# A change to a kernel

A Trainium2 kernel in raw Bass. Each change is traced through the code before it is run; then its result is given, and at the end why.

## The inputs

From the reference program:

~~~python
D_MODEL = 1024
BATCH = 1
SEQ = 512
DEPTH = 1
DEC_BATCH = 8
DEC_SEQ = 8
PAST_LEN = 1024
PAGE_SIZE = 128
GLA_HEADS = 4
GLA_DK = 64
GLA_DV = 128
GLA_GATE_RANK = 16
GLA_TAU = 16.0
GLA_CHUNK = 64
NSA_HEADS = 8
NSA_KV_HEADS = 2
NSA_GROUP = NSA_HEADS // NSA_KV_HEADS
NSA_HD = 64
CMP_LEN = 32
CMP_STRIDE = 16
SEL_BLOCK = 64
N_SEL = 8
WINDOW = 512
NSA_QBLOCK = 128
N_EXPERTS = 32
TOP_K = 4
D_EXPERT = 1024
SWIGLU_LIMIT = 7.0
SWIGLU_ALPHA = 1.702
MOE_BLOCK = 128
RMS_EPS = 1e-6
NEG_INF = -1e30
FORCE_SCORE = 1e4
GLA_QK_WIDTH = GLA_HEADS * GLA_DK
GLA_WIDTH = GLA_HEADS * GLA_DV
NSA_WIDTH = NSA_HEADS * NSA_HD
NSA_KV_WIDTH = 2 * NSA_KV_HEADS * NSA_HD
IN_SPLITS = (GLA_QK_WIDTH, GLA_QK_WIDTH, GLA_WIDTH, GLA_WIDTH, GLA_GATE_RANK,
             NSA_WIDTH, NSA_KV_WIDTH, NSA_KV_WIDTH, NSA_KV_WIDTH, 3 * NSA_HEADS)
D_IN = sum(IN_SPLITS)
MIX_WIDTH = GLA_WIDTH + NSA_WIDTH
kernel_name = "hymba_gla_nsa_moe_adaln_step"
~~~

The reference program's inputs, by name, type and shape:

~~~text
x_prompt: float32 [1, 512, 1024]
x_sample: float32 [8, 8, 1024]
c_prompt: float32 [1, 1024]
c_sample: float32 [8, 1024]
cache_cmp: float32 [1, 80, 128, 2, 2, 64]
cache_sel: float32 [1, 80, 128, 2, 2, 64]
state_win: float32 [1, 8, 512, 2, 2, 64]
state_gla: float32 [1, 8, 4, 64, 128]
page_table: int32 [8, 8]
w_ada: float32 [1, 1024, 6144]
b_ada: float32 [1, 6144]
g_mix: float32 [1, 1024]
g_ffn: float32 [1, 1024]
w_in: float32 [1, 1024, 2856]
w_a2: float32 [1, 16, 256]
b_a: float32 [1, 256]
g_gla: float32 [1, 128]
phi_pe: float32 [1, 2, 32, 64]
phi_w: float32 [1, 2, 2048, 64]
w_out: float32 [1, 1024, 1024]
w_router: float32 [1, 1024, 32]
b_router: float32 [1, 32]
w_gate: float32 [1, 32, 1024, 1024]
b_gate: float32 [1, 32, 1024]
w_up: float32 [1, 32, 1024, 1024]
b_up: float32 [1, 32, 1024]
w_down: float32 [1, 32, 1024, 1024]
b_down: float32 [1, 32, 1024]
g_final: float32 [1024]
~~~

## The kernel

This version passes the check below. Parts that the changes do not touch are left out, as marked.

~~~python
from contextlib import ExitStack
import numpy as np
import concourse.bass as bass
from concourse import mybir
F32 = mybir.dt.float32
F32R = mybir.dt.float32r
BF16 = mybir.dt.bfloat16
I32 = mybir.dt.int32
U32 = mybir.dt.uint32
ALU = mybir.AluOpType
ACT = mybir.ActivationFunctionType
AX = mybir.AxisListType
P = 128
D = 1024
KT = D // P
SEQ = 512
NSEQ, TS = 8, 8
NTOK = SEQ + NSEQ * TS
TILES = [(t * P, P) for t in range(SEQ // P)] + [(SEQ, NSEQ * TS)]
NT = len(TILES)
ST = NT - 1
PAST, PAGE = 1024, 128
GH, DK, DV, GRANK, CHUNK = 4, 64, 128, 16, 64
KVH, GRP, HD = 2, 4, 64
NE, TOPK, DE = 32, 4, 1024
# ... lines 26 to 28 left out
ARENA = 53200
# ... lines 30 to 35 left out
DIN = C_NG + 3 * KVH * GRP
NCH = 6
CW = DIN // NCH
GAPS = 16
NCMP_P = SEQ // GAPS - 1
NCMP_S = PAST // GAPS - 1
NBLK_S = PAST // 64
def constants():
    p = np.arange(P)[:, None]
    cols, parts, at = {}, [], 0
    def put(name, a):
        nonlocal at
        full = np.zeros((P, a.shape[1]), np.float32)
        full[:a.shape[0]] = a
        cols[name] = (at, a.shape[1])
        parts.append(full)
        at += a.shape[1]
    c = np.arange(P)[None, :]
    put("ident", (p == c).astype(np.float32))
    s = p % 32
    put("exp_p", np.broadcast_to(s == 0, (P, P)).astype(np.float32))
    tok = np.arange(NSEQ * TS)[None, :]
    put("exp_s", (s - 1 == tok // TS).astype(np.float32))
# ... lines 59 to 62 left out
    put("eps", np.full((P, 1), EPS, np.float32))
    put("one", np.ones((P, 1), np.float32))
    n_a = at
    put("causal", np.where(c <= p, 0, NEG))
    put("gla_p", ((p // CHUNK == c // CHUNK) & (p <= c)).astype(np.float32))
    put("gla_s", ((p // TS == tok // TS) & (p <= tok)).astype(np.float32))
    b2, t8 = p // 64, p % TS
    put("same_q", ((p // 32 == c // 32) & (p % TS == c % TS)).astype(np.float32))
    put("new_keys", np.concatenate([np.where((tok // TS == 2 * i + b2) & (tok % TS <= t8), 0, NEG)
                                    for i in range(NSEQ // 2)], 1))
    put("win_old", np.where(np.arange(TS)[None, :] > t8, 0, NEG))
    blk = np.arange(NCMP_P)[None, :]
    put("cmp_p", np.concatenate([np.where(blk * GAPS + 2 * GAPS - 1 <= t * P + p, 0, NEG)
                                 for t in range(SEQ // P) for _ in range(KVH)], 1))
    put("seq_of", (p // TS == np.arange(NSEQ)[None, :]).astype(np.float32))
    n_b = at - n_a
    pos = np.arange(NTOK)[None, :]
    put("scan", np.broadcast_to(np.where(pos < SEQ, pos % CHUNK != 0, pos % TS != 0), (P, NTOK)).astype(np.float32))
    return cols, np.ascontiguousarray(np.concatenate(parts, 1), np.float32), n_a, n_b
CONST_COLS, CONST_ARRAY, N_CONST_A, N_CONST_B = constants()
class Core:
    def __init__(self, nc, ctx, io):
        self.nc, self.ctx, self.io = nc, ctx, io
        self.arena_at = (nc.sbuf_base + 31) // 32 * 32
        self.arena = ctx.enter_context(nc.sbuf_tensor("arena", [P, ARENA], F32))
# ... lines 88 to 90 left out
    def sem(self, name, carry=False):
        s = self.nc.alloc_semaphore(name=name)
        (self.carried if carry else self.sems).append(s)
        return s
# ... lines 95 to 97 left out
        self.nc.all_engine_barrier()
    def named(self, name, at, words):
        return self.nc.alloc_sbuf_tensor_at(name, [P, words], F32, offset=self.arena_at + 4 * at)
    def take(self, words):
        at = self.top
        self.top += (words + 7) // 8 * 8
        return self.arena[:, at:at + words]
    def const(self, name):
        at, n = CONST_COLS[name]
        return self.consts[:, at:at + n]
class Stack:
    def __init__(self, core, at, end, tensor=None):
        self.tensor, self.at, self.end = core.arena if tensor is None else tensor, at, end
    def take(self, words):
        at = self.at
        self.at += (words + 7) // 8 * 8
        assert self.at <= self.end, (self.at, self.end)
        return self.tensor[:, at:at + words]
def linker(engine, sem):
    count = [0]
    def link(ins):
        count[0] += 1
        ins.then_inc(sem, 1)
        engine.wait_ge(sem, count[0])
    return link
def bcast(ap, dim, n):
    shape = list(ap.shape)
    return ap.unsqueeze(dim).to_broadcast(shape[:dim] + [n] + shape[dim:])
def project(core):
    nc, io, ps = core.nc, core.io, core.psum
    mod, proj, x, consts = core.mod, core.proj, core.x, core.consts
    ident = core.const("ident")
    own = Stack(core, core.z0, ARENA)
# ... lines 131 to 149 stand in the diff
    whigh_flat = [high[:, i * CH:(i + 1) * CH] for i in range(2)]
# ... lines 151 to 163 stand in the diff
    core.s_const = s_const
    core.mod_d = nc.dram_tensor("modulation", [9, 6 * D], F32).ap()
    s_modout = core.sem("mod_out")
# ... lines 167 to 218 stand in the diff
                    act.wait_ge(s_pj, NT * (c - 1))
# ... lines 220 to 230 stand in the diff
                    act.activation(proj[0:TILES[t][1], t, c * CW:(c + 1) * CW], ps[0:TILES[t][1], 4 + i % 4, 0:CW],
                                   ACT.Copy).then_inc(s_pja, 1)
                if t == NT - 1 and c + 2 < NCH:
                    round_weights(c + 2)
# ... lines 235 to 289 stand in the diff
                    dve.tensor_copy(proj[0:TILES[t][1], t, c * CW:(c + 1) * CW],
# ... lines 291 to 351 stand in the diff
    proj, feat, mix = core.proj, core.feat, core.mix
    ident = core.const("ident")
    own = Stack(core, core.z0, core.z1)
    scan = own.take(NTOK)
    e1 = own.take(2 * NTOK).rearrange("p (j n) -> p j n", j=2)
    e2 = own.take(2 * NTOK).rearrange("p (j n) -> p j n", j=2)
    cum = own.take(2 * NTOK).rearrange("p (j n) -> p j n", j=2)
    qd = own.take(GH * NTOK).rearrange("p (h n) -> p h n", h=GH)
    kinv = own.take(2 * NTOK).rearrange("p (j n) -> p j n", j=2)
    kend = own.take(2 * NTOK).rearrange("p (j n) -> p j n", j=2)
    kt = own.take(NT * 256).rearrange("p (t n) -> p t n", t=NT)
    att = own.take(NT * GH * P).rearrange("p (t h n) -> p t h n", t=NT, h=GH)
    qdb = own.take(GH * NSEQ * 64).rearrange("p (h b n) -> p h b n", h=GH, b=NSEQ)
    st = own.take(2 * 2 * DV).rearrange("p (u j v) -> p u j v", u=2, j=2)
    ss = own.take(NSEQ * 2 * DV).rearrange("p (b j v) -> p b j v", b=NSEQ, j=2)
    kb = own.take(2 * 256).rearrange("p (u n) -> p u n", u=2)
    wa2, ba, dec, ggla = own.take(256), own.take(2), own.take(32).rearrange("p (j c) -> p j c", j=2), own.take(DV)
    sil, sq = own.take(512), own.take(512)
    r4 = own.take(2 * 4 * NT).rearrange("p (a t h) -> p a t h", a=2, t=NT)
    maskp = core.const("gla_p").bitcast(I32)
    masks = core.const("gla_s").bitcast(I32)
    s_in, s_out = core.sem("gla_in"), core.sem("gla_out")
    s_zero, s_ft, s_fa, s_fd = (core.sem(n) for n in ("gla_zeroed", "feat_ps", "feat_by_act", "feat_by_dve"))
    s_z, s_zc, s_l, s_cum, s_e, s_df, s_ke = (core.sem(n) for n in ("gate_ps", "gate_copied", "softplus", "cum_ready", "decays", "to_end", "end_decay"))
    s_qk, s_kend, s_ktp, s_kt = (core.sem(n) for n in ("qk_decayed", "kend_ready", "kt_ps", "kt_ready"))
    s_atp, s_att, s_u, s_s, s_o = (core.sem(n) for n in ("att_ps", "att_ready", "upd_ps", "state_ready", "o_ps"))
    s_kb, s_ub, s_sb = (core.sem(n) for n in ("kb_ready", "updb_ps", "stateb_ready"))
    s_osb, s_ssq, s_r4, s_er, s_mix = (core.sem(n) for n in ("o_copied", "o_sumsq", "o_rstd", "r_exp", "gla_mixed"))
    s_dve, s_act = core.sem("dve_p2"), core.sem("act_p2")
    core.s_kvout = core.sem("kv_stored")
    core.n_kvout = 0
    page_buffers(core)
    BPB = 3
    def queries(bank, t0, n, h, e):
        q = ps[64 * e:64 * e + 64, bank, :].rearrange("p (i n) -> p i n", i=4)
        return feat[64 * h:64 * h + 64, QN + e:QN + GRP:2, t0:t0 + n], q[:, 2 * h:2 * h + 2, 0:n]
    with nc.Block() as block:
        @block.sync
        def _(sp):
            sp.dma_start(scan, io["consts"][:, N_CONST_A + N_CONST_B:]).then_inc(s_in, 16)
# ... lines 392 to 394 left out
            sp.dma_start(ggla, io["g_gla"].to_broadcast([P, DV])).then_inc(s_in, 16)
# ... lines 396 to 399 left out
            for h in range(KVH):
                rows = slice(64 * h, 64 * h + 64)
                for c in range(2):
                    for u in range(2):
                        sp.dma_start(core.phi[rows, c, :, 64 * u:64 * u + 64],
                                     io["phi_w"][0, c, u * GAPS * HD:(u + 1) * GAPS * HD].rearrange("(l d) n -> d l n", d=HD)
                                     ).then_inc(core.s_phi, 16)
                sp.dma_start(core.pe_in[0:2 * CL, rows], io["phi_pe"].rearrange("a c l d -> (a c l) d")).then_inc(core.s_phi, 16)
            for o, c in ((2, C_KC), (3, C_KS), (4, C_KW)):
                sp.dma_start(io[f"out_{o}"].rearrange("a b (t p) c h d -> p (a b t) (c h d)", p=P),
                             proj[:, 0:ST, c:c + 256]).then_inc(core.s_kvout, 16)
            for o, c in ((6, C_KC), (7, C_KS)):
                sp.dma_start(io[f"out_{o}"].rearrange("a b t c h d -> (a b t) (c h d)"),
                             proj[0:64, ST, c:c + 256]).then_inc(core.s_kvout, 16)
            for b in range(NSEQ):
                sp.dma_start(io["out_8"][0, b, SEQ - TS:SEQ].rearrange("t c h d -> t (c h d)"),
                             proj[TS * b:TS * b + TS, ST, C_KW:C_KW + 256]).then_inc(core.s_kvout, 16)
            sp.dma_start(io["out_8"][0, :, 0:SEQ - TS].rearrange("b t c h d -> b (t c h d)"),
                         io["state_win"][0, :, TS:SEQ].rearrange("b t c h d -> b (t c h d)")).then_inc(core.s_kvout, 16)
# ... lines 419 to 422 left out
            sp.wait_ge(s_s, 1 + SEQ // CHUNK)
# ... lines 424 to 438 left out
        def _(pe):
            for t, (t0, n) in enumerate(TILES):
# ... lines 441 to 447 left out
                for i, src in enumerate(srcs):
                    last = pe.transpose(ps[:, base + i // 4, (i % 4) * P:(i % 4) * P + n], src, ident[0:n, 0:n])
                    if i in (3, 7):
                        last.then_inc(s_ft, 1)
                pe.transpose(ps[0:GRANK, base + 2, 2 * P:2 * P + n], pj[:, C_GA:C_GA + GRANK],
                             ident[0:n, 0:n]).then_inc(s_ft, 1)
# ... lines 454 to 511 left out
        def _(act):
            link = linker(act, s_act)
            for t, (t0, n) in enumerate(TILES):
                base = BPB * (t % 2)
                act.wait_ge(s_ft, 3 * t + 1)
                for h in range(KVH):
                    for e in range(2):
                        act.activation(*queries(base, t0, n, h, e), ACT.Copy).then_inc(s_fa, 1)
# ... lines 520 to 523 left out
            act.activation(e1, e1, ACT.Ln, bias=core.const("one")).then_inc(s_l, 1)
# ... lines 525 to 529 left out
            act.activation(e2, cum, ACT.Exp, scale=-g16).then_inc(s_e, 1)
            act.wait_ge(s_df, 1)
            act.activation(kend, kend, ACT.Exp, scale=g16).then_inc(s_ke, 1)
            for t, (t0, n) in enumerate(TILES):
                act.wait_ge(s_ktp, t + 1)
                act.activation(kt[0:n, t, :], ps[0:n, t, 0:256], ACT.Copy).then_inc(s_kt, 1)
            for t, (t0, n) in enumerate(TILES):
                if t >= 1:
                    act.wait_ge(s_mix, t)
                act.activation(sil[0:n, :], proj[0:n, t, C_GR:C_GR + 512], ACT.Exp, scale=-1.0).then_inc(s_er, 1)
                act.wait_ge(s_o, t + 1)
                act.activation(mix[0:n, t, 0:512], ps[0:n, 2 + t % 2 if t < ST else 6, :], ACT.Copy).then_inc(s_osb, 1)
                act.wait_ge(s_ssq, t + 1)
                link(act.activation(r4[0:n, 1, t, :], r4[0:n, 0, t, :], ACT.Ln, scale=1.0 / DV,
                                    bias=core.const("eps")[0:n, :]))
                act.activation(r4[0:n, 1, t, :], r4[0:n, 1, t, :], ACT.Exp, scale=-0.5).then_inc(s_r4, 1)
        @block.vector
        def _(dve):
# ... lines 548 to 566 left out
            for j in range(2):
                dve.tensor_tensor_scan(cum[:, j, :], scan, e2[:, j, :], 0.0, ALU.mult, ALU.add).then_inc(s_cum, 1)
            dve.wait_ge(s_cum, 2)
            for a, b, c in ((0, SEQ, CHUNK), (SEQ, NTOK, TS)):
                cv = cum[:, :, a:b].rearrange("p j (c n) -> p j c n", n=c)
# ... lines 572 to 575 left out
            dve.tensor_tensor(kend, kend, feat[:, GKF:GKF + 2, :], ALU.mult).then_inc(s_kend, 1)
            dve.wait_ge(s_e, 1)
            dve.wait_ge(s_zero, 3)
            for h in range(GH):
                e0 = 64 * (h % 2)
                dve.scalar_tensor_tensor(qd[e0:e0 + 64, h, :], feat[e0:e0 + 64, GQF + h // 2, :], DK ** -0.5,
                                         e1[e0:e0 + 64, h // 2, :], ALU.mult, ALU.mult).then_inc(s_qk, 1)
            dve.tensor_tensor(kinv, feat[:, GKF:GKF + 2, :], e2, ALU.mult).then_inc(s_qk, 1)
# ... lines 584 to 600 left out
            def finish_tile(t):
# ... lines 602 to 615 left out
                dve.tensor_tensor(o, o, sil[0:n, :], ALU.mult).then_inc(s_mix, 1)
# ... lines 617 to 622 left out
            for b in range(NSEQ):
                if b >= 2:
                    dve.wait_ge(s_ub, b - 1)
                dve.tensor_scalar(kb[0:64, b % 2, :], kt[0:64, ST, :], core.const("seq_of")[0:64, b:b + 1], None,
                                  ALU.mult).then_inc(s_kb, 1)
# ... lines 628 to 636 left out
SLOTS = 8
NTILE = NSEQ * PAST // (2 * PAGE)
SUBS = PAST // GAPS
def page_buffers(core):
    own = Stack(core, 0, core.z_consts)
    core.phi = own.take(2 * GAPS * P).rearrange("p (c l n) -> p c l n", c=2, l=GAPS)
    early = own.take(SLOTS // 2 * 512).rearrange("p (u n) -> p u n", u=SLOTS // 2)
    core.pages = [early[:, i, :] for i in range(SLOTS // 2)]
    core.pe_in = own.take(P)
    core.page_no = own.take(64).bitcast(I32)
    core.s_phi, core.s_pageno = (core.sem(n, carry=True) for n in ("phi_in", "page_numbers_in"))
    core.s_page = [[core.sem(f"page_in{i}_{u}", carry=True) for u in range(2)] for i in range(SLOTS)]
# ... lines 649 to 655 left out
def compress(core):
    nc, io, ps = core.nc, core.io, core.psum
    proj, ident = core.proj, core.const("ident")
    own = Stack(core, core.z0, core.z1)
    NB = NCMP_S
    core.kc = own.take((NSEQ + 1) * NB).rearrange("p (s n) -> p s n", n=NB)
    core.vc = own.take((NSEQ + 1) * P).rearrange("p (s n) -> p s n", n=P)
    kc, vc = core.kc, core.vc
    core.z_att = own.at
    phi, pe_in = core.phi, core.pe_in
    late = own.take(SLOTS // 2 * 512).rearrange("p (u n) -> p u n", u=SLOTS // 2)
    core.pages = pages = core.pages + [late[:, i, :] for i in range(SLOTS // 2)]
# ... lines 668 to 684 left out
    def evacuate(eng, n, copy):
        kind, i = ROUNDS[n]
        src = ps[:, n % 4, :]
# ... lines 688 to 692 left out
        if kind == "tile":
# ... lines 694 to 696 left out
            at = (i % (NTILE // 2)) * n0
# ... lines 698 to 702 left out
    with nc.Block() as block:
# ... lines 704 to 718 left out
        def _(pe):
# ... lines 720 to 742 left out
            def accumulate(half, upto):
                pe.wait_ge(s_tra, (upto + 1) // 2)
                pe.wait_ge(s_trd, upto // 2)
                for c in range(2):
                    for l in range(GAPS):
                        for h in range(KVH):
                            if half == 1 and l == 0:
                                pe.wait_ge(s_whole, 2 * c + h + 1)
                            rows = slice(64 * h, 64 * h + 64)
# ... lines 752 to 764 left out
        def _(act):
            def copy(o, s):
                return act.activation(o, s, ACT.Copy)
            def move_half(half):
                n = subs(half)
                for g in range(4):
# ... lines 771 to 775 left out
                    act.activation(part[to, c, 0:n], ps[of, 4 + g, 0:n], ACT.Copy).then_inc(s_part, 1)
            def finish(half):
                for c, dst in enumerate((kc, vT)):
# ... lines 779 to 784 left out
                    act.activation(out, blocks, ACT.Identity, bias=pe_bias).then_inc(s_vt if c else s_kc, 1)
                    if half == 0:
                        act.activation(dst[:, NSEQ, 0:NCMP_P], whole[:, 0, c, SUB_P:SUB_P + NCMP_P], ACT.Identity,
                                       bias=pe_bias).then_inc(s_vt if c else s_kc, 1)
# ... lines 789 to 799 left out
        def _(dve):
            def add_halves(half):
                n = subs(half)
                for g in range(4):
                    c, h = divmod(g, 2)
                    dve.wait_ge(s_part, 4 * half + g + 1)
                    rows = slice(64 * h, 64 * h + 64)
                    dve.tensor_tensor(whole[rows, half, c, 0:n - 1], ps[rows, 4 + g, h:n - 1 + h],
                                      part[rows, c, 1 - h:n - h], ALU.add).then_inc(s_whole, 1)
# ... lines 809 to 817 left out
def past_buffers(core):
    top = Stack(core, core.z1 - 4 * PAST // PAGE * 256 - 64, core.z1)
    core.table = top.take(64).bitcast(I32)
    core.sel = top.take(4 * PAST // PAGE * 256).rearrange("p (u k n) -> p u k n", u=4, k=PAST // PAGE)
    core.win = core.proj[:, 0:ST, 0:SEQ // P * 256].rearrange("p u (k n) -> p u k n", k=SEQ // P)
    core.s_table = core.sem("table2_in", carry=True)
    core.s_sel = [core.sem(f"sel_in{i}", carry=True) for i in range(4)]
    core.s_win = [core.sem(f"old_win_in{i}", carry=True) for i in range(4)]
def load_past(core, eng, b):
    cache = core.io["cache_sel"].rearrange("a n t c h d -> (a n) t (c h d)")
    old_win = core.io["state_win"].rearrange("a b (k p) c h d -> (a b) p k (c h d)", p=P)
    for k in range(PAST // PAGE):
        at = b * PAST // PAGE + k
# ... lines 831 to 833 left out
    eng.dma_start(core.win[:, b % 4, :, :], old_win[b]).then_inc(core.s_win[b % 4], 16)
def prompt_attention(core):
    nc, io, ps = core.nc, core.io, core.psum
    proj, feat, mix, ident, kc, vc = core.proj, core.feat, core.mix, core.const("ident"), core.kc, core.vc
    own = Stack(core, core.z_att, core.z1)
    core.gates = own.take(NT * 24).rearrange("p (t n) -> p t n", t=NT)
    core.identb = own.take(P // 2).bitcast(BF16)
    core.maskb = own.take((P + 256 + 8 + 8 * NCMP_P) // 2).bitcast(BF16)
    core.z_samp = own.at
# ... lines 843 to 851 left out
    tmp = own.take(6 * HD).rearrange("p (b n) -> p b n", b=6)
# ... lines 853 to 861 left out
    with nc.Block() as block:
        @block.gpsimd
        def _(pool):
            for h in range(KVH):
                rows = slice(64 * (1 - h), 64 * (1 - h) + 64)
                pool.memset(kz[rows, :, h, :], 0.0).then_inc(s_zero, 1)
                pool.memset(kzc[rows, h * NCMP_P:(h + 1) * NCMP_P], 0.0).then_inc(s_zero, 1)
# ... lines 869 to 887 left out
        def _(act):
            act.activation(gates[:, 0:ST, :], proj[:, 0:ST, C_NG:C_NG + 24], ACT.Exp, scale=-1.0)
            act.activation(gates[0:64, ST, :], proj[0:64, ST, C_NG:C_NG + 24], ACT.Exp, scale=-1.0).then_inc(s_ge, 1)
            def exps(u):
                nk = (u // GRP + 1) * P
                act.wait_ge(s_mx, u + 1)
                for h in range(KVH):
                    act.activation(pc[:, u % 2, h, :], ps[:, 4, h * NCMP_P:(h + 1) * NCMP_P], ACT.Exp, scale=SC,
                                   bias=mx[:, u % 2, h:h + 1], accum_out=su[:, u % 2, h:h + 1])
                for b in range(2):
                    for h in range(KVH):
                        last = act.activation(pp[:, u % 2, b, h, 0:nk], ps[:, 2 * b + h, 0:nk], ACT.Exp, scale=SC,
                                              bias=mx[:, u % 2, 2 + 2 * b + h:3 + 2 * b + h],
                                              accum_out=su[:, u % 2, 2 + 2 * b + h:3 + 2 * b + h])
                last.then_inc(s_p, 1)
            exps(0)
            for u in range(NU):
                mine = [k for k in range(NR * u, NR * u + NR) if k % 2 == 0]
                for i, k in enumerate(mine):
                    if i == 1 and u + 1 < NU:
                        exps(u + 1)
                    move_pT(act, k, lambda o, s: act.activation(o, s, ACT.Copy)).then_inc(s_pta, 1)
        @block.vector
        def _(dve):
            link = linker(dve, s_dve)
            dve.wait_ge(s_zero, 4)
            for h in range(KVH):
                rows = slice(64 * h, 64 * h + 64)
# ... lines 916 to 919 left out
            at = 0
# ... lines 921 to 929 left out
            def maxima(u):
# ... lines 931 to 940 left out
                dve.tensor_scalar(m, m, -SC, BIG, ALU.mult, ALU.min).then_inc(s_mx, 1)
            maxima(0)
            for u in range(NU):
# ... lines 944 to 954 left out
                cv = c.rearrange("p (b h) -> p b h", h=KVH)
# ... lines 956 to 958 left out
                dve.tensor_tensor(tmp, o, bcast(c, 2, HD), ALU.mult).then_inc(s_ou, 1)
                dve.wait_ge(s_ou, u + 1)
                dst = mix[:, t, 512:1024].rearrange("p (h g d) -> p g h d", h=KVH, g=GRP)[:, g]
# ... lines 962 to 1024 left out
def sample_attention(core):
    nc, io, ps = core.nc, core.io, core.psum
    proj, feat, mix, ident, kc, vc = core.proj, core.feat, core.mix, core.const("ident"), core.kc, core.vc
    gates, identb, maskb = core.gates, core.identb, core.maskb
    own = Stack(core, core.z_samp, core.z1 - 4 * PAST // PAGE * 256 - 64)
    sel, win, s_vin, s_win = core.sel, core.win, core.s_sel, core.s_win
# ... lines 1031 to 1060 left out
    def evacuate(eng, n, copy):
        kind, i, r = rounds[n]
        src = ps[:, T0 + n % 3, :]
        eng.wait_ge(s_tr, n + 1)
        if kind == "p":
            rows = 64 if r == 2 else P
# ... lines 1067 to 1074 left out
    with nc.Block() as block:
# ... lines 1076 to 1105 left out
        def _(act):
# ... lines 1107 to 1113 left out
            for i in range(NU):
# ... lines 1115 to 1119 left out
                act.activation(pc[:, 0:NCMP_S], pc[:, 0:NCMP_S], ACT.Exp, scale=SC, bias=mx[:, 0:1],
                               accum_out=su[:, 0:1]).then_inc(s_ec, 1)
# ... lines 1122 to 1129 left out
        def _(dve):
# ... lines 1131 to 1136 left out
            for h in range(KVH):
                rows = slice(64 * h, 64 * h + 64)
# ... lines 1139 to 1193 left out
        def _(pe):
# ... lines 1195 to 1201 left out
            def keys(i):
                for r in range(6):
# ... lines 1204 to 1211 left out
                    for k in range(4):
                        src = sel[:, b % 4, 4 * q + k, 0:P] if q < 2 else win[:, b % 4, k, 0:P]
                        last = pe.transpose(ps[:, T0 + n % 3, k * P:(k + 1) * P], src, ident)
                    last.then_inc(s_tr, 1)
            def scores(i):
# ... lines 1217 to 1222 left out
                def rows(s, bank, a, b, rhs, stop):
# ... lines 1224 to 1280 left out
def output_and_router(core):
    nc, io, ps = core.nc, core.io, core.psum
    x, mix, ident = core.x, core.mix, core.const("ident")
    own = Stack(core, core.pf, core.z1)
    core.gate2 = own.take(2 * D).rearrange("p (w n) -> p w n", w=2)
    core.blocks = own.take(NSLOT + 5).bitcast(I32)
    core.z_moe = own.at
# ... lines 1288 to 1295 left out
    gffn, br, junk = own.take(D), own.take(NE), own.take(D)
    h2 = own.take(2 * D).rearrange("p (u n) -> p u n", u=2)
    h2T = own.take(KT * P).rearrange("p (k n) -> p k n", k=KT)
    stat = own.take(2 * NT)
# ... lines 1300 to 1318 left out
    core.h2_d = nc.dram_tensor("h2_rows", [NTOK + BLK, D], F32).ap()
    core.ffn_d = nc.dram_tensor("ffn_rows", [NTOK + BLK, D], F32).ap()
    core.slot_d = nc.dram_tensor("slot_rows", [NSLOT * BLK, 2], I32).ap()
    core.bias_d = nc.dram_tensor("bias_parts", [NE, 3, 3 * D], BF16).ap()
# ... lines 1323 to 1329 left out
    s_scat, s_x = core.sem("slots_scattered"), core.sem("x_again_in")
    s_h2o = [s_hd, s_hd1]
    core.w, core.mats, core.s_w = expert_weights(core)
    with nc.Block() as block:
        @block.sync
        def _(sp):
            sp.dma_start(wout, io["w_out"].rearrange("a (p k) n -> (a p) k n", k=KT)).then_inc(s_wo, 16)
            for t, (t0, n) in enumerate(TILES):
                src = io["x_prompt"][0, t0:t0 + n, :] if t < ST else io["x_sample"].rearrange("b t d -> (b t) d")
# ... lines 1339 to 1473 left out
            dve.tensor_copy(beforeb, core.const("before"))
# ... lines 1475 to 1551 left out
QK = KT // 4
# ... lines 1553 to 1556 left out
    core.moe = Stack(core, 0, words, core.named("expert_buffers", core.z_moe, words))
# ... lines 1558 to 1566 left out
    nc, ps = core.nc, core.psum
# ... lines 1568 to 1573 left out
    own = core.moe
    ident, one = own.take(P), own.take(1)
    w, s_w = core.w, core.s_w
    bias = own.take(2 * 512 // 2).bitcast(BF16).rearrange("p (m n) -> p m n", m=2)
# ... lines 1578 to 1588 left out
    s_g, s_u, s_sig, s_a, s_atp, s_ah, s_at = (core.sem(n) for n in (
        "gate_read", "up_read", "sigmoid", "act_ready", "aT_ps", "aT_rounded", "aT_split"))
    s_y, s_yo, s_t = core.sem("down_read"), core.sem("rows_added"), core.sem("swiglu_part")
    s_tok, s_none = core.sem("tokens_taken"), core.sem("none_ready")
    s_const = core.sem("constants_in")
# ... lines 1594 to 1717 left out
            def product(m, xs, bank, before):
                for q in range(4):
                    j = 4 * m + q
                    pe.wait_ge(s_rest, before + q + 1)
                    for i in range(QK):
                        kt = QK * q + i
                        hi = [high[:, j % RING_Q, i, c * 512:(c + 1) * 512] for c in range(2)]
                        lo = [rest[:, j % RING_Q, i, c * 512:(c + 1) * 512] for c in range(2)]
                        terms = [(xs[0], hi[0], 0), (xs[0], hi[1], 1), (xs[0], lo[0], 0), (xs[0], lo[1], 1),
                                 (xs[1], hi[0], 0), (xs[1], hi[1], 1)]
                        for x, wt, c in terms:
                            last = pe.matmul(ps[:, bank + c, :], x[:, kt * P:(kt + 1) * P].bitcast(F32R), wt.bitcast(F32R),
                                             start=False, stop=(kt == KT - 1 and x is xs[1]))
                    last.then_inc(s_used, 1)
# ... lines 1732 to 1899 left out
    nc, io = core.nc, core.io
    x, gate2 = core.x, core.gate2
    own = Stack(core, core.z_moe, ARENA)
    f = own.take(NT * D).rearrange("p (t d) -> p t d", t=NT)
    junk, gfin = own.take(2 * D).rearrange("p (u d) -> p u d", u=2), own.take(D)
    out = own.take(NT * D).rearrange("p (t d) -> p t d", t=NT)
    stat = own.take(2 * NT)
    s_gf, s_one, s_x, s_rs, s_o, s_out, s_act, s_dve = (core.sem(n) for n in (
        "g_final_in", "stat_filled", "x_final", "rstd3_ready", "out_ready", "out_stored", "act_p8", "dve_p8"))
# ... lines 1909 to 1958 left out
def build(nc, io, stages=None):
    with ExitStack() as ctx:
        core = Core(nc, ctx, io)
        core.x = core.take(NT * D).rearrange("p (t d) -> p t d", t=NT)
        core.mod = core.take(3 * 512).rearrange("p (b n) -> p b n", b=3)
        core.z_consts = core.top
        core.consts = core.take(N_CONST_A + N_CONST_B)
        core.pf = core.top
        core.proj_flat = core.take(NT * DIN)
        core.proj = core.proj_flat.rearrange("p (t n) -> p t n", t=NT)
        core.z0, core.z1 = core.top, core.top + ZONE
        mixed = Stack(core, core.z1, ARENA)
        core.mix = mixed.take(NT * D).rearrange("p (t d) -> p t d", t=NT)
        core.feat = mixed.take(NF * NTOK).rearrange("p (i n) -> p i n", i=NF)
# ... lines 1973 to 1975 left out
def kernel(**inputs):
# ... lines 1977 to 1979 left out
    arrays, io = {}, {}
    for name in INPUTS:
        a = np.ascontiguousarray(inputs[name])
        arrays["in_" + name] = a
        io[name] = nc.dram_tensor("in_" + name, a.shape, mybir.dt.from_np(a.dtype), kind="ExternalInput").ap()
    arrays["consts"] = CONST_ARRAY
    io["consts"] = nc.dram_tensor("consts", CONST_ARRAY.shape, F32, kind="ExternalInput").ap()
    for i, shape in enumerate(OUTPUTS):
        io[f"out_{i}"] = nc.dram_tensor(f"out_{i}", shape, F32, kind="ExternalOutput").ap()
# ... lines 1989 to 1991 left out
~~~

## The check

Each version is built for the chip and then run in the instruction-level simulator with its race detector on. The run must end, and the outputs must be finite and agree with the reference within bounds. A version can fail by a data race, a semaphore race, a deadlock, NaN or inf, wrong values, a read of memory that it has not written, or a refusal by the build. The simulator fills memory that was never written with NaN and refuses most reads of bytes that still belong to an earlier tile.

## Change 1, to the kernel above

~~~diff
--- before.py
+++ after.py
@@ -131,19 +131,22 @@
     CH = KT * CW
     landing, low, high = (core.named(name, own.at + at * CH, n * CH)
                           for name, at, n in (("w_in_landing", 0, 3), ("w_in_low", 0, 3), ("w_in_high", 3, 2)))
-    ring = own.take(5 * CH)
+    own.take(3 * CH)
+    early = [core.arena[:, own.at + i * 4 * D:own.at + (i + 1) * 4 * D].rearrange("p (k n) -> p k n", k=2) for i in range(4)]
+    own.take(2 * CH)
     hTh, hTl = (core.named(name, own.at + i * KT * NTOK, KT * NTOK).rearrange("p (k n) -> p k n", k=KT)
                 for i, name in enumerate(("hT_high", "hT_low")))
     own.take(2 * KT * NTOK)
     tmp = own.take(2 * D).rearrange("p (a n) -> p a n", a=2)
     scT = own.take(KT * 9).rearrange("p (k n) -> p k n", k=KT)
-    stat = own.take(2 * NT)
+    shiftT, scaleT = (core.named(name, own.at + i * KT * 9, KT * 9).rearrange("p (k n) -> p k n", k=KT)
+                      for i, name in enumerate(("shift_columns", "scale_columns")))
+    own.take(2 * KT * 9)
+    gT, stat = own.take(KT), own.take(2 * NT)
     pr = core.proj_flat
-    ada = pr[:, 9 * D:13 * D].rearrange("p (a n) -> p a n", a=4)
-    junk = ring[:, 4 * CH:4 * CH + D]
-    c9, cexp, brow = pr[0:9, 0:D], pr[0:9, D:2 * D], pr[0:1, 2 * D:2 * D + 6 * D]
-    gmix = pr[:, 8 * D:9 * D]
-    piece = [ring[:, i * 6 * D:(i + 1) * 6 * D] for i in range(2)]
+    c9, cexp, junk = pr[0:9, 0:D], pr[0:9, D:2 * D], pr[:, 2 * D:3 * D]
+    hT = core.named("hT_full", core.pf + 3 * D, KT * NTOK).rearrange("p (k n) -> p k n", k=KT)
+    late = [core.arena[:, i * 2 * D:(i + 1) * 2 * D] for i in range(2)]
     wflat = [landing[:, i * CH:(i + 1) * CH] for i in range(3)]
     wchunk = [w.rearrange("p (k n) -> p k n", k=KT) for w in wflat]
     wlow_flat = [low[:, i * CH:(i + 1) * CH] for i in range(3)]
@@ -151,13 +154,20 @@
     wlow, whigh = ([w.rearrange("p (k n) -> p k n", k=KT) for w in flat] for flat in (wlow_flat, whigh_flat))
     w_ada = io["w_ada"].rearrange("a (p k) n -> (a p) k n", k=KT)
     w_in = io["w_in"].rearrange("a (p k) n -> (a p) k n", k=KT)
+    STEPS = NCH * NT
+    LATE = 2 * KT
+    place_of = {NT + 3 * q // 2: q for q in range(LATE)}
+    step_of = {q: i for i, q in place_of.items()}
+    C_PS, ADA, XT = 0, 1, 4
     s_const, s_c, s_x, s_b, s_g = (core.sem(n) for n in ("const_in", "c_in", "x_in", "b_ada_in", "g_mix_in"))
-    s_ada = [core.sem(f"ada_in{i}") for i in range(2)]
+    s_early = [core.sem(f"ada_early_in{i}") for i in range(4)]
+    s_late = [core.sem(f"ada_late_in{i}") for i in range(2)]
     s_win = [core.sem(f"win_in{i}") for i in range(3)]
-    s_adaused = core.sem("ada_used")
+    s_lateused = core.sem("ada_late_used")
     s_cexp, s_silu, s_cT, s_scT = (core.sem(n) for n in ("c_exp", "c_silu", "cT_ps", "scT_ready"))
-    s_mod, s_modcp, s_exps, s_expd = (core.sem(n) for n in ("mod_ps", "mod_ready", "expand_ps", "expand_read"))
-    s_rstd, s_h, s_hps, s_hT, s_hT2 = (core.sem(n) for n in ("rstd_ready", "h_ready", "hT_ps", "hT_by_act", "hT_by_dve"))
+    s_mod, s_modcp, s_modT, s_scaled = (core.sem(n) for n in ("mod_ps", "mod_ready", "modT_ps", "modT_ready"))
+    s_one, s_rstd, s_xn, s_xT, s_xTa, s_xTd = (core.sem(n) for n in ("sumsq_filled", "rstd_ready", "x_normed", "normedT_ps", "normedT_by_act", "normedT_by_dve"))
+    s_full, s_hh, s_hl = (core.sem(n) for n in ("modulated", "modulated_rounded", "modulated_split"))
     s_pj, s_pja, s_pjd = (core.sem(n) for n in ("proj_ps", "proj_by_act", "proj_by_dve"))
     s_wh, s_wl = core.sem("w_in_rounded"), core.sem("w_in_split")
     s_dve, s_act = core.sem("dve_p1"), core.sem("act_p1")
@@ -167,52 +177,61 @@
     with nc.Block() as block:
         @block.sync
         def _(sp):
-            sp.dma_start(core.consts, io["consts"][:, 0:N_CONST_A + N_CONST_B]).then_inc(s_const, 16)
+            def load_w_in(c):
+                if c >= 3:
+                    sp.wait_ge(s_pj, NT * (c - 2))
+                sp.dma_start(wchunk[c % 3], w_in[:, :, c * CW:(c + 1) * CW]).then_inc(s_win[c % 3], 16)
+            def load_late(q):
+                if q == 0:
+                    sp.wait_ge(s_xn, NT)
+                if q >= 2:
+                    sp.wait_ge(s_lateused, q - 1)
+                kt, b = divmod(q, 2)
+                sp.dma_start(late[q % 2], w_ada[:, kt, (1 + b) * 2 * D:(2 + b) * 2 * D]).then_inc(s_late[q % 2], 16)
             sp.dma_start(c9[0:1, :], io["c_prompt"]).then_inc(s_c, 16)
             sp.dma_start(c9[1:9, :], io["c_sample"]).then_inc(s_c, 16)
-            for kt in range(KT):
-                if kt >= 2:
-                    sp.wait_ge(s_adaused, kt - 1)
-                sp.dma_start(piece[kt % 2], w_ada[:, kt, :]).then_inc(s_ada[kt % 2], 16)
-                if kt == 0:
-                    sp.dma_start(brow, io["b_ada"]).then_inc(s_b, 16)
-                    sp.dma_start(gmix, io["g_mix"].to_broadcast([P, D])).then_inc(s_g, 16)
-                if kt == 1:
-                    for t, (t0, n) in enumerate(TILES):
-                        src = io["x_prompt"][0, t0:t0 + n, :] if t < ST else io["x_sample"].rearrange("b t d -> (b t) d")
-                        sp.dma_start(x[0:n, t, :], src).then_inc(s_x, 16)
-            for c in range(NCH):
-                if c == 0:
-                    sp.wait_ge(s_adaused, KT - 1)
-                elif c == 1:
-                    sp.wait_ge(s_mod, 1)
-                elif c >= 3:
-                    sp.wait_ge(s_pj, NT * (c - 2))
-                sp.dma_start(wchunk[c % 3], w_in[:, :, c * CW:(c + 1) * CW]).then_inc(s_win[c % 3], 16)
-            sp.wait_ge(s_modcp, 4)
+            sp.dma_start(core.consts, io["consts"][:, 0:N_CONST_A + N_CONST_B]).then_inc(s_const, 16)
+            for t, (t0, n) in enumerate(TILES):
+                src = io["x_prompt"][0, t0:t0 + n, :] if t < ST else io["x_sample"].rearrange("b t d -> (b t) d")
+                sp.dma_start(x[0:n, t, :], src).then_inc(s_x, 16)
+            for i in range(4):
+                sp.dma_start(early[i], w_ada[:, 2 * i:2 * i + 2, 0:2 * D]).then_inc(s_early[i], 16)
             for j in range(4):
-                sp.dma_start(core.mod_d.rearrange("s (b j n) -> s b j n", b=3, j=4)[:, :, j, :],
-                             mod[32 * j:32 * j + 9, :, :]).then_inc(s_modout, 16)
+                sp.dma_start(mod[32 * j:32 * j + 9, :, :], io["b_ada"].rearrange("a (b j n) -> a b j n", b=3, j=4)[:, :, j, :]
+                             .to_broadcast([9, 3, 512])).then_inc(s_b, 16)
+            sp.dma_start(gT, io["g_mix"].rearrange("a (p k) -> (a p) k", k=KT)).then_inc(s_g, 16)
+            for c in range(3):
+                load_w_in(c)
+            load_late(0)
+            load_late(1)
+            for i in range(NT, STEPS):
+                if i % NT == 0 and i // NT + 2 < NCH:
+                    load_w_in(i // NT + 2)
+                if i in place_of and place_of[i] + 2 < LATE:
+                    load_late(place_of[i] + 2)
+            sp.wait_ge(s_modcp, 8)
+            for j in range(4):
+                sp.dma_start(core.mod_d.rearrange("s (b j n) -> s b j n", b=3, j=4)[:, 1:3, j, :],
+                             mod[32 * j:32 * j + 9, 1:3, :]).then_inc(s_modout, 16)
             sp.wait_ge(s_modout, 64)
-        def h_rows(dst, t):
-            t0, n = TILES[t]
-            return dst[:, :, t0:t0 + n].rearrange("p (a k) n -> p a k n", a=2)
-        def h_banks(t):
+        def x_banks(t):
             n = TILES[t][1]
-            return ps[:, 2 * (t % 2):2 * (t % 2) + 2, 0:4 * n].rearrange("p a (k n) -> p a k n", k=4)
+            return ps[:, XT + 2 * (t % 2):XT + 2 * (t % 2) + 2, 0:4 * n].rearrange("p a (k n) -> p a k n", k=4)
         @block.scalar
         def _(act):
             link = linker(act, s_act)
             act.wait_ge(s_c, 32)
             act.activation(cexp, c9, ACT.Exp, scale=-1.0).then_inc(s_cexp, 1)
             act.wait_ge(s_x, 16 * NT)
+            act.wait_ge(s_one, 1)
+            for t, (t0, n) in enumerate(TILES):
+                link(act.activation(junk[0:n, :], x[0:n, t, :], ACT.Square, accum_out=stat[0:n, t:t + 1]))
             act.wait_ge(s_const, 16)
-            for t, (t0, n) in enumerate(TILES):
-                link(act.activation(junk[0:n, :], x[0:n, t, :], ACT.Square, accum_out=stat[0:n, t:t + 1]))
-                link(act.activation(stat[0:n, NT + t:NT + t + 1], stat[0:n, t:t + 1], ACT.Ln,
-                                    scale=1.0 / D, bias=core.const("eps")[0:n, :]))
-                act.activation(stat[0:n, NT + t:NT + t + 1], stat[0:n, NT + t:NT + t + 1], ACT.Exp,
-                               scale=-0.5).then_inc(s_rstd, 1)
+            link(act.activation(stat[:, NT:2 * NT], stat[:, 0:NT], ACT.Ln, scale=1.0 / D, bias=core.const("eps")))
+            act.activation(stat[:, NT:2 * NT], stat[:, NT:2 * NT], ACT.Exp, scale=-0.5).then_inc(s_rstd, 1)
+            for t, (t0, n) in enumerate(TILES):
+                act.wait_ge(s_xT, t + 1)
+                act.activation(hT[:, 0:4, t0:t0 + n], x_banks(t)[:, 0], ACT.Copy).then_inc(s_xTa, 1)
             def round_weights(c):
                 act.wait_ge(s_win[c % 3], 16 * (c // 3 + 1))
                 if c >= 2:
@@ -220,11 +239,11 @@
                 act.activation(whigh_flat[c % 2].bitcast(F32R), wflat[c % 3], ACT.Copy).then_inc(s_wh, 1)
             act.wait_ge(s_mod, 1)
             round_weights(0)
-            for t, (t0, n) in enumerate(TILES):
-                act.wait_ge(s_hps, 2 * t + 2)
-                act.activation(h_rows(hTh, t).bitcast(F32R), h_banks(t), ACT.Copy).then_inc(s_hT, 1)
+            for kt in range(KT):
+                act.wait_ge(s_full, kt + 1)
+                act.activation(hTh[:, kt, :].bitcast(F32R), hT[:, kt, :], ACT.Copy).then_inc(s_hh, 1)
             round_weights(1)
-            for i in range(NCH * NT):
+            for i in range(STEPS):
                 c, t = divmod(i, NT)
                 if i % 2 == 0:
                     act.wait_ge(s_pj, i + 1)
@@ -235,55 +254,65 @@
         @block.vector
         def _(dve):
             link = linker(dve, s_dve)
+            dve.memset(stat, 1.0).then_inc(s_one, 1)
             dve.wait_ge(s_cexp, 1)
             link(dve.tensor_scalar(cexp, cexp, 1.0, None, ALU.add))
             link(dve.reciprocal(cexp, cexp))
             dve.tensor_tensor(c9, c9, cexp, ALU.mult).then_inc(s_silu, 1)
             dve.wait_ge(s_cT, 1)
-            dve.tensor_copy(scT, ps[:, 0, 0:KT * 9].rearrange("p (k n) -> p k n", k=KT)).then_inc(s_scT, 1)
-            dve.wait_ge(s_mod, 1)
-            for j in range(4):
-                dve.tensor_copy(mod[32 * j:32 * j + 9, :, :], ps[32 * j:32 * j + 9, 1:4, :]).then_inc(s_modcp, 1)
-            dve.wait_ge(s_g, 16)
-            for who in range(2):
-                rows = P if who == 0 else TILES[ST][1]
-                bank = 4 if who == 0 else 0
-                for n in range(4):
-                    dve.wait_ge(s_exps, 4 * who + n + 1)
-                    dst = ada[0:rows, 2 * who + n // 2, (n % 2) * 512:(n % 2) * 512 + 512]
-                    if n < 2:
-                        ins = dve.tensor_copy(dst, ps[0:rows, bank + n, :])
-                    else:
-                        ins = dve.scalar_tensor_tensor(dst, ps[0:rows, bank + n, :], 1.0,
-                                                       gmix[0:rows, (n % 2) * 512:(n % 2) * 512 + 512], ALU.add, ALU.mult)
-                    ins.then_inc(s_expd, 1)
+            dve.tensor_copy(scT, ps[:, C_PS, 0:KT * 9].rearrange("p (k n) -> p k n", k=KT)).then_inc(s_scT, 1)
+            dve.wait_ge(s_rstd, 1)
+            def columns(t):
+                t0, n = TILES[t]
+                dve.wait_ge(s_xT, t + 1)
+                dve.tensor_copy(hT[:, 4:8, t0:t0 + n], x_banks(t)[:, 1]).then_inc(s_xTd, 1)
+            for t, (t0, n) in enumerate(TILES):
+                if t >= 2:
+                    dve.wait_ge(s_xT, t - 1)
+                dve.tensor_scalar(tmp[0:n, t % 2, :], x[0:n, t, :], stat[0:n, NT + t:NT + t + 1], None, ALU.mult
+                                  ).then_inc(s_xn, 1)
+                if t >= 1:
+                    columns(t - 1)
+            columns(NT - 1)
+            def take_mod(b, count):
+                dve.wait_ge(s_mod, count)
+                for j in range(4):
+                    rows = slice(32 * j, 32 * j + 9)
+                    dve.tensor_tensor(mod[rows, b, :], mod[rows, b, :], ps[rows, ADA + b, :], ALU.add).then_inc(s_modcp, 1)
             def rest_of_weights(c):
                 dve.wait_ge(s_wh, c + 1)
                 dve.tensor_tensor(wlow_flat[c % 3].bitcast(F32R), wflat[c % 3], whigh_flat[c % 2], ALU.subtract).then_inc(s_wl, 1)
-            def rest_of_rows(t):
-                dve.wait_ge(s_hT, t + 1)
-                for a in range(2):
-                    t0, n = TILES[t]
-                    last = dve.tensor_tensor(hTl[:, 4 * a:4 * a + 4, t0:t0 + n].bitcast(F32R),
-                                             ps[:, 2 * (t % 2) + a, 0:4 * n].rearrange("p (k n) -> p k n", k=4),
-                                             hTh[:, 4 * a:4 * a + 4, t0:t0 + n], ALU.subtract)
-                last.then_inc(s_hT2, 1)
-            dve.wait_ge(s_expd, 8)
-            for t, (t0, n) in enumerate(TILES):
-                who = 2 * (t == ST)
-                dve.wait_ge(s_rstd, t + 1)
-                if t >= 2:
-                    dve.wait_ge(s_hps, 2 * (t - 1))
-                link(dve.scalar_tensor_tensor(tmp[0:n, t % 2, :], x[0:n, t, :], stat[0:n, NT + t:NT + t + 1],
-                                              ada[0:n, who + 1, :], ALU.mult, ALU.mult))
-                dve.tensor_tensor(tmp[0:n, t % 2, :], tmp[0:n, t % 2, :], ada[0:n, who, :], ALU.add).then_inc(s_h, 1)
-                if t >= 1:
-                    rest_of_rows(t - 1)
-                if t == 1:
-                    rest_of_weights(0)
-            rest_of_rows(NT - 1)
+            dve.wait_ge(s_b, 64)
+            take_mod(0, 1)
+            dve.wait_ge(s_modT, 1)
+            dve.wait_ge(s_g, 16)
+            for n in range(4):
+                rows = slice(64 * (n % 2), 64 * (n % 2) + 64)
+                src = ps[rows, XT + n, 0:KT * 9].rearrange("p (k s) -> p k s", k=KT)
+                if n < 2:
+                    dve.tensor_copy(shiftT[rows], src).then_inc(s_scaled, 1)
+                else:
+                    dve.scalar_tensor_tensor(scaleT[rows], src, 1.0, bcast(gT[rows, :], 2, 9), ALU.add, ALU.mult
+                                             ).then_inc(s_scaled, 1)
+            dve.wait_ge(s_scaled, 4)
+            dve.wait_ge(s_xTa, NT)
+            dve.wait_ge(s_xTd, NT)
+            def full(kt):
+                s = hT[:, kt, SEQ:NTOK].rearrange("p (b t) -> p b t", t=TS)
+                dve.tensor_scalar(hT[:, kt, 0:SEQ], hT[:, kt, 0:SEQ], scaleT[:, kt, 0:1], shiftT[:, kt, 0:1], ALU.mult, ALU.add)
+                link(dve.tensor_tensor(s, s, bcast(scaleT[:, kt, 1:9], 2, TS), ALU.mult))
+                dve.tensor_tensor(s, s, bcast(shiftT[:, kt, 1:9], 2, TS), ALU.add).then_inc(s_full, 1)
+            def rest_of_rows(kt):
+                dve.wait_ge(s_hh, kt + 1)
+                dve.tensor_tensor(hTl[:, kt, :].bitcast(F32R), hT[:, kt, :], hTh[:, kt, :], ALU.subtract).then_inc(s_hl, 1)
+            full(0)
+            rest_of_weights(0)
+            for kt in range(KT):
+                if kt + 1 < KT:
+                    full(kt + 1)
+                rest_of_rows(kt)
             rest_of_weights(1)
-            for i in range(NCH * NT):
+            for i in range(STEPS):
                 c, t = divmod(i, NT)
                 if i % 2 == 1:
                     dve.wait_ge(s_pj, i + 1)
@@ -291,61 +320,80 @@
                                     ps[0:TILES[t][1], 4 + i % 4, 0:CW]).then_inc(s_pjd, 1)
                 if t == NT - 1 and c + 2 < NCH:
                     rest_of_weights(c + 2)
+            dve.wait_ge(s_mod, 2)
+            for b in (1, 2):
+                for j in range(4):
+                    rows = slice(32 * j, 32 * j + 9)
+                    dve.tensor_tensor(mod[rows, b, :], mod[rows, b, :], ps[rows, ADA + b, :], ALU.add).then_inc(s_modcp, 1)
         @block.tensor
         def _(pe):
             pe.wait_ge(s_const, 16)
             pe.wait_ge(s_silu, 1)
             cv = c9.rearrange("s (p k) -> s k p", k=KT)
             for kt in range(KT):
-                last = pe.transpose(ps[:, 0, kt * 9:kt * 9 + 9], cv[:, kt, :], ident[0:9, 0:9])
+                last = pe.transpose(ps[:, C_PS, kt * 9:kt * 9 + 9], cv[:, kt, :], ident[0:9, 0:9])
             last.then_inc(s_cT, 1)
+            for t, (t0, n) in enumerate(TILES):
+                pe.wait_ge(s_xn, t + 1)
+                if t >= 2:
+                    pe.wait_ge(s_xTa, t - 1)
+                    pe.wait_ge(s_xTd, t - 1)
+                xv = tmp[0:n, t % 2, :].rearrange("s (p k) -> s k p", k=KT)
+                for kt in range(KT):
+                    last = pe.transpose(ps[:, XT + 2 * (t % 2) + kt // 4, (kt % 4) * n:(kt % 4) * n + n], xv[:, kt, :],
+                                        ident[0:n, 0:n])
+                last.then_inc(s_xT, 1)
+            def modulation(kt, b, piece):
+                for j in range(4):
+                    last = pe.matmul(ps[32 * j:32 * j + 9, ADA + b, :], scT[:, kt, :], piece[:, j * 512:(j + 1) * 512],
+                                     start=(kt == 0), stop=(kt == KT - 1))
+                return last
             pe.wait_ge(s_scT, 1)
-            pe.wait_ge(s_b, 16)
             for kt in range(KT):
-                pe.wait_ge(s_ada[kt % 2], 16 * (kt // 2 + 1))
-                for n in range(12):
-                    b, j = divmod(n, 4)
-                    out = ps[32 * j:32 * j + 9, 1 + b, :]
-                    if kt == 0:
-                        pe.matmul(out, core.const("exp_p")[0:1, 0:9], brow[:, n * 512:(n + 1) * 512], start=True, stop=False)
-                    last = pe.matmul(out, scT[:, kt, :], piece[kt % 2][:, n * 512:(n + 1) * 512],
-                                     start=False, stop=(kt == KT - 1))
-                last.then_inc(s_adaused if kt < KT - 1 else s_mod, 1)
-            pe.wait_ge(s_modcp, 4)
-            for who, (name, rows, bank) in enumerate((("exp_p", P, 4), ("exp_s", 64, 0))):
-                for n in range(4):
-                    j = n % 4
-                    pe.matmul(ps[0:rows, bank + n, :], core.const(name)[32 * j:32 * j + 9, 0:rows],
-                              mod[32 * j:32 * j + 9, 0, :], start=True, stop=True).then_inc(s_exps, 1)
-            for t, (t0, n) in enumerate(TILES):
-                pe.wait_ge(s_h, t + 1)
-                if t >= 2:
-                    pe.wait_ge(s_hT, t - 1)
-                    pe.wait_ge(s_hT2, t - 1)
-                else:
-                    pe.wait_ge(s_expd, 8)
-                hv = tmp[0:n, t % 2, :].rearrange("s (p k) -> s k p", k=KT)
+                if kt % 2 == 0:
+                    pe.wait_ge(s_early[kt // 2], 16)
+                last = modulation(kt, 0, early[kt // 2][:, kt % 2, :])
+            last.then_inc(s_mod, 1)
+            pe.wait_ge(s_xTa, NT)
+            pe.wait_ge(s_xTd, NT)
+            for n in range(4):
+                pe.wait_ge(s_modcp, n + 1)
+                rows = slice(32 * n, 32 * n + 9)
+                mv = mod[rows, 0, :].rearrange("s (p k) -> s k p", k=KT)
                 for kt in range(KT):
-                    last = pe.transpose(ps[:, 2 * (t % 2) + kt // 4, (kt % 4) * n:(kt % 4) * n + n], hv[:, kt, :],
-                                        ident[0:n, 0:n])
-                    if kt % 4 == 3:
-                        last.then_inc(s_hps, 1)
-            pe.wait_ge(s_hT, NT)
-            pe.wait_ge(s_hT2, NT)
-            for i in range(NCH * NT):
+                    last = pe.matmul(ps[64 * (n % 2):64 * (n % 2) + 64, XT + n, kt * 9:kt * 9 + 9], mv[:, kt, :],
+                                     ident[rows, 32 * n:32 * n + 9], start=True, stop=True)
+            last.then_inc(s_modT, 1)
+            pe.wait_ge(s_scaled, 4)
+            def terms(c):
+                return ((hTh, whigh[c % 2]), (hTh, wlow[c % 3]), (hTl, whigh[c % 2]))
+            def product(c, t, kt):
+                t0, n = TILES[t]
+                for j, (h, w) in enumerate(terms(c)):
+                    last = pe.matmul(ps[0:n, 4 + (NT * c + t) % 4, 0:CW], h[:, kt, t0:t0 + n].bitcast(F32R),
+                                     w[:, kt, :].bitcast(F32R), start=(kt == 0 and j == 0),
+                                     stop=(kt == KT - 1 and j == 2))
+                return last
+            pe.wait_ge(s_wl, 1)
+            for kt in range(KT):
+                pe.wait_ge(s_hl, kt + 1)
+                for t in range(ST):
+                    last = product(0, t, kt)
+                    if kt == KT - 1:
+                        last.then_inc(s_pj, 1)
+            for i in range(ST, STEPS):
                 c, t = divmod(i, NT)
-                t0, n = TILES[t]
                 if t == 0:
                     pe.wait_ge(s_wl, c + 1)
-                if i >= 4:
-                    pe.wait_ge(s_pja if i % 2 == 0 else s_pjd, (i - 4) // 2 + 1)
+                pe.wait_ge(s_pja if i % 2 == 0 else s_pjd, (i - 4) // 2 + 1)
                 for kt in range(KT):
-                    terms = [(hTh, whigh[c % 2]), (hTh, wlow[c % 3]), (hTl, whigh[c % 2])]
-                    for j, (h, w) in enumerate(terms):
-                        last = pe.matmul(ps[0:n, 4 + i % 4, 0:CW], h[:, kt, t0:t0 + n].bitcast(F32R),
-                                         w[:, kt, :].bitcast(F32R), start=(kt == 0 and j == 0),
-                                         stop=(kt == KT - 1 and j == 2))
+                    last = product(c, t, kt)
                 last.then_inc(s_pj, 1)
+                if i in place_of:
+                    q = place_of[i]
+                    pe.wait_ge(s_late[q % 2], 16 * (q // 2 + 1))
+                    last = modulation(q // 2, 1 + q % 2, late[q % 2])
+                    last.then_inc(s_lateused if q < LATE - 1 else s_mod, 1)
 QN, KSF, KWF, GQF, GKF, GAF, NF = 0, 4, 5, 6, 8, 10, 11
 def gla(core):
     nc, io, ps = core.nc, core.io, core.psum
~~~

### Trace

1. The diff, hunk by hunk.
- Hunk 1: `ring` goes. New are `early[0..3]`, `shiftT`, `scaleT`, `gT`, `hT` (`hT_full`) and `late[0..1]`; `junk` moves into `proj_flat`.
- Hunk 2: `STEPS = 30`, `LATE = 16`, `place_of`, banks `C_PS, ADA, XT = 0, 1, 4`, new semaphores.
- Hunk 3: sync queue reordered with `load_w_in` and `load_late`; `b_ada` is broadcast into `mod`; `mod_d` gets only `1:3`; ScalarE statistics are batched; `hT[:, 0:4]` is copied from PSUM.
- Hunk 4: ScalarE rounds `hT` into `hTh` per `kt`.
- Hunk 5: VectorE normalises into `tmp`, fills `hT[:, 4:8]`, adds `mod`, builds `shiftT`/`scaleT`, modulates, splits.
- Hunk 6: late `mod` adds; TensorE transposes, modulation matmuls, products reordered.

2. Layout, in words from z0. `DIN` = 256+256+512+512+16+512+256·3+24 = 2856, `CW` = 476, `CH` = 3808. `landing` covers 0..11424 and `high` 11424..19040. `early[i]` starts after `take(3 * CH)` and holds 4096 words each: 11424..27808. `hTh` is 19040..23648 (8·576 = 4608), `hTl` 23648..28256, `tmp` starts at 28256. So `early` aliases `high`, `hTh` and `hTl`, but neither `landing` nor `tmp`. Growth of the stack is about 150 words.

3. Are the `early` reads over before those aliases are written? TensorE puts `s_mod` on the last early matmul, and the Trainium skill, "TensorE: Matmul & The Clock Gate", states that matmuls complete in program order. ScalarE runs `act.wait_ge(s_mod, 1)` before `round_weights(0)` and the `hTh` writes. VectorE waits `s_mod >= 1` in `take_mod(0, 1)` before any `hTl` write. `load_w_in(0..2)` writes only `landing`, so the dropped waits on `s_adaused` and `s_mod` are not needed.

4. `late[i]` is `arena[0..4096]`, the first tiles of `core.x` if `core.top` starts at 0; that initial value is left out. The readers of `x` are the `Square` activations and the normalising `tensor_scalar`. `load_late(0)` waits `s_xn >= 5`, and `load_late(1)` follows that wait on the same queue. The `s_xn` increments follow `s_rstd`, which follows five linked `Square`s. `output_and_router` has a semaphore `x_again_in` and a loop over the `x` sources; the DMA line itself is left out.

5. `hT_full` lies at `proj_flat` 3072..7680, `junk` at 2048..3072, `c9`/`cexp` at 0..2048. The first `proj` write by ScalarE (i = 0, words 0..476) waits `s_pj >= 1`. That increment comes on `kt = 7`, after `pe.wait_ge(s_hl, 8)`, and `s_hl` 8 follows `s_hh` 8, the last reads of `hT`. `c9` was read by transposes earlier on TensorE. All later `proj` writes wait higher `s_pj` values.

6. Statistics. The batched `Ln` reads `stat[:, 0:5]` on 128 partitions, while tile 4 fills only 0..63. `dve.memset(stat, 1.0).then_inc(s_one, 1)` and `act.wait_ge(s_one, 1)` cover the rest with finite values. `s_const` is waited before `eps` is read.

7. Transposes of `x`. Tile t uses banks 4+2(t%2) and the next: 4,5 / 6,7 / 4,5 / 6,7 / 4,5. ScalarE reads index 0 (bank 4 or 6), VectorE index 1 (bank 5 or 7), so these two engines share no bank. At t = 2 TensorE waits `s_xTa, s_xTd >= 1`; at t = 4, `>= 3`. VectorE at t = 2 waits `s_xT >= 1` before rewriting `tmp[0]`. Its order is xn0, xn1, columns(0), xn2, columns(1): TensorE t = 2 needs xn 3 and columns(0), both reachable. No cycle.

8. Early modulation. Bank 1, four quadrants `32j:32j+9`, each with `start` at `kt == 0`. The Trainium skill, "PSUM — Partial Sum Buffer", states that groups in different quadrants of one bank are independent. `take_mod(0, 1)` reads bank 1 after all matmuls, and `mod` after `s_b >= 64` (four DMAs).

9. Column form of `mod`. Index of `mod_d` is (b, j, n), so b = 0 holds shift in j = 0,1 and scale in j = 2,3. `mv` splits 512 as p = 64, k = 8, so feature = 512·(n%2) + 8p + k = 8·(p + 64·(n%2)) + k, matching `xv` and `gT`. Shapes: stationary [9, 64], moving [9, 9], output [64, 9]. The row tiles 32n each write their own bank 4+n, after `s_xTa, s_xTd >= 5`. Each `kt` matmul has `start=True`, which clears bits and leaves the other columns' data. `s_modcp >= n+1` maps to quadrant n, since one in-order engine increments it.

10. `full(kt)`. It follows `s_scaled >= 4`, `s_xTa >= 5`, `s_xTd >= 5`. Formula: xn·((1+scale)·g) + shift, equal to the old one. The first `tensor_scalar` writes `hT[:, kt, 0:512]` with no increment of its own. The next instruction is `link`ed and VectorE's queue is strict FIFO, and `s_full` comes after that link. ScalarE waits `s_full`, and `rest_of_rows` waits `s_hh`. The passing kernel's unmarked `exps` activations agree with this reading. The two ops on `s` are separated by the link.

11. Products, chunk 0. Tiles 0..3 accumulate in banks 4..7, one group per bank, after `s_scaled >= 4` has freed those banks. `s_pj` rises 1..4 in tile order. ScalarE reads bank 4 at `s_pj >= 1` while TensorE writes bank 5. At i = 4: `s_pja >= 1`; i = 5: `s_pjd >= 1`; i = 29: `s_pjd >= 13`, that is step 25, bank 5. `s_wl >= 1`: VectorE runs `full(0)`, then `rest_of_weights(0)`, which needs `s_wh` 1, given by ScalarE before it waits on `s_full`.

12. Late pieces. `place_of` keys for q = 0..15: 5, 6, 8, 9, 11, 12, 14, 15, 17, 18, 20, 21, 23, 24, 26, 27, all distinct and below 30. Slot q%2 and bank 2 + q%2, `kt = q // 2`. `load_late(q)` waits `s_lateused >= q-1`, the use of q-2; q = 15 needs 14, and q = 0..14 give 15. `s_late` values 16·(q//2+1) have one DMA in flight per slot. Sync at i = 5: `load_w_in(3)` waits `s_pj >= 5`, then late 2 waits on q = 0 used after step 5. At i = 10: `load_w_in(4)` waits `s_pj >= 10` after late 5, which waited q = 3 at step 9. At i = 15: `load_w_in(5)` waits 15 after late 8 (q = 6 used, step 14). ScalarE's `round_weights(3)` after step 9 blocks until w3 lands, which was issued at step 5; `round_weights(4)` after step 14, `(5)` after step 19, likewise. No cycle.

13. Banks 2 and 3 were unused before the late groups; banks 4..7 traffic does not clear their bits. q = 15 raises `s_mod` to 2; VectorE adds eight slices.

14. Output of `mod`. `s_modcp` counts 4 from `take_mod(0, 1)` and 8 from the final loop, 12 in all. The sync queue waits `sp.wait_ge(s_modcp, 8)`. The value 8 is reached after the four b = 1 adds. The DMAs then read `mod[32 * j:32 * j + 9, 1:3, :]`, which includes b = 2, written by increments 9..12. Is there another order? The sync queue's earlier waits are `s_xn >= 5` from VectorE and, at their highest, `s_lateused >= 14` and `s_pj >= 15` from TensorE, all before those adds. Nothing orders the b = 2 `tensor_tensor` writes with these DMA reads.

15. Other effects. `mod_d[:, 0]` is no longer written; its readers are left out, so nothing is concluded.

16. Weighing. Steps 2 to 13 close. Step 14 shows an unordered write and DMA read of `mod[rows, 2, :]` on every schedule, as no wait reaches 12. All increments come from one in-order engine, so the wait is unambiguous and the fault is a data race. The forecast is a data race on `mod` at the end of `project`.

Verdict before the run: it fails with a data race (chance of passing: 4 in 100).

### Result

The version failed with a data race.

~~~text
RaceCondition: Single-core race (core 0)
READ(arena) without proper synchronization with prior op WRITE(arena) which is DVE instruction #81, but this READ is only synchronized with DVE instructions through #80. The current op is SDMA packets on HWDGE queue of SP (qSPDynamicHW) engines 0,1,2,3,4,5,6,7,8 (#39 on engine 0).
Prior Instruction I-356 : DVE TensorTensor out=[dt.float32@arena_set+6144:[[53200, 9], [1, 512]]] in=[dt.float32@arena_set+6144:[[53200, 9], [1, 512]], dt.float32@banks_set+1536:[[4096, 9], [1, 512]]] op=AluOpType.add  update:S[mod_ready]++1
Current Instruction I-118 :  SP DMACopy wait:S[mod_ready]>=8 out=[dt.float32@modulation_set+2048:[[6144, 9], [2048, 2], [1, 512]]] in=[dt.float32@arena_set+5632:[[53200, 9], [512, 2], [1, 512]]] queue=qSPDynamicHW mode=Copy oob_is_err=True cce_op=AluOpType.bypass single_packet=False ant_dge_precooked=True  update:S[mod_out]+=16
~~~

## Trying a fix

Step 14 of the trace already found this fault. The read is the `mod_out` DMA at arena word 5632, waiting `mod_ready` >= 8; the unordered write is DVE instruction #81 at word 6144, the b = 2 slice. The repair has to wait for all 12 increments.

~~~diff
--- before.py
+++ after.py
@@ -210,5 +210,5 @@
                 if i in place_of and place_of[i] + 2 < LATE:
                     load_late(place_of[i] + 2)
-            sp.wait_ge(s_modcp, 8)
+            sp.wait_ge(s_modcp, 12)
             for j in range(4):
                 sp.dma_start(core.mod_d.rearrange("s (b j n) -> s b j n", b=3, j=4)[:, 1:3, j, :],
~~~

`s_modcp` gets 4 increments from `take_mod(0, 1)` and 8 from the closing loop, so 12 is reached and covers the last b = 2 write before any `mod_d` DMA starts. The final adds wait only on `s_mod`, which the sync queue has already fed through `load_late(15)`, so no cycle arises. A second fault could still show in later phases, in left-out readers of `mod_d` or in the reuse of `x`; both seem less likely than a pass. Chance of passing: 88 in 100.

The patched version passed the check.

The run confirms the count of 12; the patched version was not run on a chip. It cures the fault and orders slightly more than the bytes require: the DMAs for `j` = 0 to 2 need counts 9 to 11, so "has to wait for all 12" holds for the last. "wait only on `s_mod`" names the adds' own wait: VectorE, in order, first passes its `s_pj` and `s_wh` waits, and those need nothing that the sync queue issues after the patched wait, so there is still no cycle. The doubts about left-out lines were guesses.

## Why change 1 failed

The deciding rule comes from the code's count: the wait before a read must reach the increment of the last write to the bytes read, or of a later compute instruction of that engine, unless another wait, an explicit drain or a barrier already orders the read after that write. Before the change, `s_modcp` had four increments, each on a copy of all three slices, and the queue waited for 4. After it there are twelve, each on one slice, and 8 covers only `b` = 0 and `b` = 1.

A chip is exposed too (not run): the Trainium skill, "Trainium Architecture — The Big Picture", states that engines synchronize only through semaphores, so the `b` = 2 part of `mod_d` could receive bias without the product.

The trace in hindsight. Step 14 decided it. Step 4 took the case that `core.top` starts at 0; the offsets 5632 and 6144 in the message confirm it. Steps 4 and 15 left points open that depend on left-out lines, the reload of `x` and the readers of `mod_d`; the patched version keeps both changes and passed, which settles them in the simulator. Step 10's `tensor_scalar` without its own increment also stands in the patched version and drew no race report; on a chip, not run.

To carry over. When a change splits one producer into an early and a late group that increment the same semaphore, total the increments of both groups and check that each reader waits for the count of the last write inside the range it reads, unless another wait, an explicit drain or a barrier already orders it after that write.
